# A change to a kernel

A Trainium2 kernel in raw Bass. Each change is traced through the code before it is run; then its result is given, and at the end why.

## The inputs

From the reference program:

~~~python
D_MODEL = 1024
BATCH = 1
SEQ = 1024
DEPTH = 2
N_MIXERS = 3
NORM_EPS = 1e-6
ROPE_THETA = 10000.0
RET_HEADS = 4
RET_QK_DIM = D_MODEL // RET_HEADS
RET_V_DIM = 2 * D_MODEL // RET_HEADS
RET_CHUNK = 128
LRU_WIDTH = -(-(4 * D_MODEL // 3) // 256) * 256
LRU_BLOCKS = 8
LRU_BLOCK_W = LRU_WIDTH // LRU_BLOCKS
LRU_C = 8.0
CONV_WIDTH = 4
SWA_HEAD_DIM = 64
SWA_Q_HEADS = D_MODEL // SWA_HEAD_DIM
SWA_KV_HEADS = 4
SWA_GROUP = SWA_Q_HEADS // SWA_KV_HEADS
SWA_WINDOW = 128
SWA_BLOCK = 128
FFN_HIDDEN = -(-(8 * D_MODEL // 3) // 256) * 256
N_RET = len(range(0, DEPTH, N_MIXERS))
N_LRU = len(range(1, DEPTH, N_MIXERS))
N_SWA = len(range(2, DEPTH, N_MIXERS))
kernel_name = 'hybrid_retention_rglru_swa_sink_decoder'
~~~

The reference program's inputs, by name, type and shape:

~~~text
x: float32 [1, 1024, 1024]
positions: int32 [1, 1024]
mix_norm: float32 [2, 1024]
ffn_norm: float32 [2, 1024]
final_norm: float32 [1024]
ret_w_in: float32 [1, 1024, 6144]
ret_w_out: float32 [1, 2048, 1024]
lru_w_in: float32 [1, 1024, 3072]
lru_conv_w: float32 [1, 4, 1536]
lru_conv_b: float32 [1, 1536]
lru_w_r: float32 [1, 8, 192, 192]
lru_b_r: float32 [1, 8, 192]
lru_w_i: float32 [1, 8, 192, 192]
lru_b_i: float32 [1, 8, 192]
lru_lambda: float32 [1, 1536]
lru_w_out: float32 [1, 1536, 1024]
swa_w_qkv: float32 [0, 1024, 1536]
swa_b_qkv: float32 [0, 1536]
swa_sinks: float32 [0, 16]
swa_w_out: float32 [0, 1024, 1024]
swa_b_out: float32 [0, 1024]
ffn_w_gu: float32 [2, 1024, 5632]
ffn_w_down: float32 [2, 2816, 1024]
~~~

## The kernel

This version passes the check below. Parts that the changes do not touch are left out, as marked.

~~~python
from collections import namedtuple
from contextlib import ExitStack
import concourse.bass as bass
from concourse import mybir
from concourse.alu_op_type import AluOpType as ALU
ACT = mybir.ActivationFunctionType
AX_X = mybir.AxisListType.X
F32 = mybir.dt.float32
F32R = mybir.dt.float32r
I32 = mybir.dt.int32
P = 128
D = 1024
S = 1024
KT = D // P
SB = S // P
BANK = 512
EPS = 1e-6
HEADS = 4
# ... lines 19 to 22 left out
GT = 3
# ... lines 24 to 28 left out
CHUNK, N_CHUNKS = 2, 4
ITEM = CHUNK * P
ITEMS = HEADS * N_CHUNKS
SCORES = [(1, P), (0, 2 * P)]
SCORE_N = 3 * P
KEYS_AT = (P, 0)
GATE_TILES = (1, 0, 2)
# ... lines 36 to 44 left out
H_Q11, H_T1, H_T3, H_T2, H_Q22, H_T4, H_Q21 = range(7)
H_OF = (H_Q11, H_T1, H_T3, H_T2, H_Q21, H_T4, H_Q22)
BANK_OF = (0, 1, 2, 3, 0, 1, 2)
PRODUCTS = 7
# ... lines 49 to 58 left out
D_TO = ((0, 0), (0, 0), (0, 1), (1, 1), (1, 1), (1, 0), (0, 1))
# ... lines 60 to 66 left out
IN_UNITS = 24
OUT_UNITS = 64
PROJECTED = 7 * IN_UNITS
RETENTION = Counts(PROJECTED, PROJECTED, 5 * IN_UNITS, 4 * IN_UNITS, IN_UNITS, 0, 0, 0, 0, 0, IN_UNITS // 2,
                   IN_UNITS // 2)
OUT = RETENTION.after(Counts(OUT_UNITS, OUT_UNITS, 0, 0, 0, 0, 0, 0, 0, 0, OUT_UNITS // 8, OUT_UNITS // 8))
NOTHING = Counts(*[0] * 12)
def counts(pairs, fours):
# ... lines 75 to 81 stand in the diff
def turned_no(r):
    return sum(IN_ORDER[i][0] in "qk" for i in range(r))
def plain_no(r):
    return r - turned_no(r)
def gate_no(r):
    return r - HEADS * 4
# ... lines 88 to 100 stand in the diff
NEXT_TO_LAST, LAST = counts(2, sum(GROUPS_OF_4)), counts(3, sum(GROUPS_OF_4))
END_1 = counts(4, sum(GROUPS_OF_4))
# ... lines 103 to 109 left out
PLACES_FIRST = [(u, p) for p in (0, 4, 1, 2, 3) for u in range(2)] + [(u, p) for u in range(2) for p in (5, 6)]
AT = {up: i for i, up in enumerate(PLACES)}
AT_FIRST = {up: i for i, up in enumerate(PLACES_FIRST)}
# ... lines 113 to 115 left out
FOUR = range(4)
HN_ACT = ([(w, k) for k in FOUR for w in ("Q11h", "q11")] + [(w, k) for k in FOUR for w in ("Q21h", "q21")]
          + [("T1h", 0), ("q12", 0), ("q12", 1), ("T1h", 1), ("T1h", 2), ("q12", 2), ("T1h", 3), ("q12", 3)]
          + [("T3h", k) for k in FOUR] + [("Q22h", k) for k in (0, 1, 3, 2)] + [("T2h", k) for k in FOUR]
          + [("T4h", k) for k in FOUR])
HN_DVE = ([("Q11l", k) for k in FOUR] + [("Q21l", k) for k in FOUR]
          + [("T1", k) for k in FOUR] + [("T1l", 0), ("T1l", 1), ("T3", 0), ("T1l", 2), ("T1l", 3)]
          + [("T3", k) for k in (1, 2, 3)] + [("T2", k) for k in (0, 1, 3, 2)] + [("Q22l", 0)] + [("T3l", k) for k in FOUR]
# ... lines 124 to 129 stand in the diff
    return (HT_BANK_RET if layer == RET else HT_BANK)[i]
BY_ACT, BY_DVE, LAST_BLOCK = (1, 3, 5), (0, 2, 4, 6), SB - 1
# ... lines 132 to 134 left out
C_MIX, C_FFN, C_CONV, C_CONVB, C_BR, C_BI, C_LAM = 0, 16, 32, 80, 92, 104, 116
class Tally:
    def __init__(self, sem):
        self.sem, self.base, self.n, self.turn, self.per = sem, 0, 0, None, 0
    def loop(self, turn, per):
        self.turn, self.per, self.start = turn, per, self.n
# ... lines 141 to 143 left out
        self.turn = None
# ... lines 145 to 150 left out
def build(nc, x, positions, mix_norm, ffn_norm, final_norm, ret_w_in, ret_w_out, lru_w_in, lru_conv_w,
# ... lines 152 to 154 left out
    with ctx:
        def sb(name, cols, dt=F32, stack=ctx):
            return stack.enter_context(nc.sbuf_tensor(name, [P, cols], dt))
        def sem(name):
            return ctx.enter_context(nc.semaphore(name))
        with ExitStack() as one:
            sb("below_item", 32, F32, one)
            iq_hi, iq_lo = sb("item_q_hi", 2 * ITEM, F32R, one), sb("item_q_lo", 2 * ITEM, F32R, one)
            ik_hi, ik_lo = sb("item_k_hi", 2 * ITEM, F32R, one), sb("item_k_lo", 2 * ITEM, F32R, one)
# ... lines 164 to 169 left out
        X = sb("residual", SB * D)
        R3 = sb("gate_buf", 8 * 512)
        ident = sb("ident", P)
        cols = sb("cols", P)
        gc_conv, gc_gate = sb("gc_conv", 24), sb("gc_gate", 24)
        ssq, rstd, invf, small = sb("ssq", 16), sb("rstd", 8), sb("invf", 1), sb("small", 72)
# ... lines 176 to 178 left out
        def over(kb, name, cols, dt=F32):
            with ExitStack() as one:
                if kb:
                    sb(f"below_{name}", int(kb * 256), F32, one)
                return sb(name, cols, dt, one)
        fa_hi, fa_lo = over(0, "f_act_hi", CT * S, F32R), over(32, "f_act_lo", CT * S, F32R)
        t_a, t_b = over(0, "h_sum_a", 4 * 512), over(32, "h_sum_b", 4 * 512)
        t_q = over(82, "h_q11", 4 * 512)
        f_raw, f_sum = over(12, "f_raw", 8 * 512), over(28, "f_sum", 2 * 512)
# ... lines 188 to 194 stand in the diff
        score, vec = over(168, "score", SCORE_N), over(168, "vec", P)
        pos = over(40, "pos", S, I32)
        ang, tmp, rs, rc = (X[:, i * S:(i + 1) * S] for i in (1, 2, 3, 4))
        rows_raw = (over(0, "rows_o", 4 * 512), over(32, "rows_g", 4 * 512))
# ... lines 199 to 206 left out
        H_hi, H_lo = over(56, "f_h_hi", PRODUCTS * 2048, F32R), over(112, "f_h_lo", PRODUCTS * 2048, F32R)
# ... lines 208 to 213 left out
        dk = sb("square", 640)
# ... lines 215 to 220 left out
        ps = ctx.enter_context(nc.psum_tensor("ps", [P, 8 * BANK], F32))
# ... lines 222 to 228 left out
        def item_rows(b, d, blk):
            c = d * ITEM + blk * P
            return b[0][:, c:c + P], b[1][:, c:c + P]
# ... lines 232 to 240 stand in the diff
        def out_ring(w):
            return wo[w % RING][0][:], wo[w % RING][1][:]
        def bank(e, a=0, n=BANK):
            return ps[:, (e % 8) * BANK + a:(e % 8) * BANK + a + n]
# ... lines 245 to 268 left out
        def xn_at(half, s):
            if s < 4:
                return r3(4 + s) if half == 0 else r3(s)
            return (xn_0, xn_1)[half][:, (s - 4) * 512:(s - 3) * 512]
# ... lines 273 to 278 stand in the diff
        def t_cut(k):
            return slice(k * 512, (k + 1) * 512)
# ... lines 281 to 288 left out
        def d_cut(form, j=None):
# ... lines 290 to 314 left out
        def r3(i, n=1):
            return R3[:, i * 512:(i + n) * 512]
# ... lines 317 to 320 left out
        x_in = [sem(f"x_in{i}") for i in range(SB)]
        vec_in, fn_in = sem("vec_in"), sem("fn_in")
        raw_in = [sem(f"raw_in{i}") for i in range(RING)]
        w_rounded, w_ready, w_begun = sem("w_rounded"), sem("w_ready"), sem("w_begun")
        ident_ready, vec_T, cols_ready = sem("ident_ready"), sem("vec_T"), sem("cols_ready")
        psum_full, psum_free = sem("psum_full"), sem("psum_free")
        dve_step, act_step = sem("dve_step"), sem("act_step")
        n_sq, n_sq_dve, n_var, n_root, n_rstd = (
            sem("n_sq"), sem("n_sq_dve"), sem("n_var"), sem("n_root"), sem("n_rstd"))
        xn_dve, xn_act, h_rounded = sem("xn_dve"), sem("xn_act"), sem("h_rounded")
        table_arg = sem("table_arg")
        pos_in, mask_in, decay_in, rope_in = sem("pos_in"), sem("mask_in"), sem("decay_in"), sem("rope_in")
        r_c11, r_sil, r_rope = sem("r_c11"), sem("r_sil"), sem("r_rope")
        r_spill = [sem("r_spill0"), sem("r_spill1")]
        r_qin, r_vin, r_ost = sem("r_qin"), sem("r_vin"), sem("r_ost")
        r_qh, r_qk, r_keys, r_scored = sem("r_qh"), sem("r_qk"), sem("r_keys"), sem("r_scored")
        r_kth, r_kt, r_mask, r_sch, r_sc = sem("r_kth"), sem("r_kt"), sem("r_mask"), sem("r_sch"), sem("r_sc")
# ... lines 338 to 344 stand in the diff
        f_mm, f_ev, f_t, f_sig = sem("f_mm"), sem("f_ev"), sem("f_t"), sem("f_sig")
        f_act, f_rounded, f_ready = sem("f_act"), sem("f_rounded"), sem("f_ready")
        f_s = sem("f_s")
        hn_full, hn_act, hn_dve, hn_pool = sem("hn_full"), sem("hn_act"), sem("hn_dve"), sem("hn_pool")
        hx_act, hx_dve = sem("hx_act"), sem("hx_dve")
        lam_e, lam_sp = sem("lam_e"), sem("lam_sp")
        wri_in, wri_zero, wri_round, wri_ready = (
            sem("wri_in"), sem("wri_zero"), sem("wri_round"), sem("wri_ready"))
        u_rounded, u_ready = sem("u_rounded"), sem("u_ready")
        gelu_done, gc_ready = sem("gelu_done"), sem("gc_ready")
        r_sig, i_sig, r_tanh, a_exp, t_root = (
            sem("r_sig"), sem("i_sig"), sem("r_tanh"), sem("a_exp"), sem("t_root"))
        l_scan, y_out, y_rounded, y_ready = (
            sem("l_scan"), sem("y_out"), sem("y_rounded"), sem("y_ready"))
# ... lines 359 to 361 left out
        def _(sp):
# ... lines 363 to 379 left out
            def in_rows(r):
                kind, h, i = IN_ORDER[r]
# ... lines 382 to 388 left out
            def spill(r):
# ... lines 390 to 392 left out
                kind = IN_ORDER[r][0]
# ... lines 394 to 417 left out
                return src[:, :, at:at + size].rearrange("d p n -> p d n")
            def load_qk(it):
# ... lines 420 to 425 stand in the diff
                    sp.dma_start(dst[:].rearrange("p (d n) -> p d n", d=2),
                                 tokens(in_dram[2 * r:2 * r + 2], 2, c * ITEM, ITEM)).then_inc(r_qin, 16)
            def load_v(it):
# ... lines 429 to 434 left out
                sp.dma_start(v_raw[:].rearrange("p (d n) -> p d n", d=4),
                             tokens(in_dram[2 * r:2 * r + 4], 4, c * ITEM, ITEM)).then_inc(r_vin, 16)
            def store_o(it):
                h, c = divmod(it, N_CHUNKS)
                sp.wait_ge(r_oc, 2 * it + 2)
                sp.dma_start(tokens(o_dram[4 * h:4 * h + 4], 4, c * ITEM, ITEM),
# ... lines 441 to 448 stand in the diff
                    sp.wait_ge(r_o, 2 * ITEMS)
                sp.wait_ge(r_ost, 16 * N_CHUNKS * (h + 1))
                r = in_no("g", h)
                spilled(r)
# ... lines 453 to 459 stand in the diff
                    sp.wait_ge(f_wready, PROJECTED - (0 if w >= 4 else PRODUCTS))
# ... lines 461 to 463 left out
            def x_again(half):
                for s in range(4 * half, 4 * half + 4):
                    sp.dma_start(X[:, s * D:(s + 1) * D], x[0, s * P:(s + 1) * P, :]).then_inc(x_back[half], 16)
            def retention():
# ... lines 468 to 479 left out
                sp.dma_start(mask[:], causal[:, 0:SCORE_N]).then_inc(mask_in, 16)
# ... lines 481 to 486 left out
                for r in range(2, IN_UNITS):
# ... lines 488 to 494 stand in the diff
                            in_weights(r + 2, PRODUCTS * (r + 1))
                        for it, part in PARTS.get(PRODUCTS * r + p, ()):
                            if part == 1 and it + 1 < ITEMS:
                                load_qk(it + 1)
                            if part == 3:
# ... lines 500 to 521 stand in the diff
            def ffn(layer):
# ... lines 523 to 626 left out
            for s in range(LAST_BLOCK):
# ... lines 628 to 631 left out
                sp.dma_start(out[0, s * P:(s + 1) * P, :], X[:, s * D:(s + 1) * D]).then_inc(out_done, 16)
            at = LAST_BLOCK * D
            sp.wait_ge(out_dve, len(BY_DVE) + 1)
            sp.dma_start(out[0, LAST_BLOCK * P:S, 0:512], X[:, at:at + 512]).then_inc(out_done, 16)
            sp.wait_ge(out_act, len(BY_ACT) + 1)
            sp.dma_start(out[0, LAST_BLOCK * P:S, 512:D], X[:, at + 512:at + D]).then_inc(out_done, 16)
            sp.wait_ge(out_done, 16 * (SB + 1))
        @block.gpsimd
        def _(pool):
            nc.gpsimd.memset(ident[:], 0.0).then_inc(ident_ready, 1)
# ... lines 642 to 649 stand in the diff
                cut = slice(slot * 512, (slot + 1) * 512)
                hi, lo = (w_hi[:, cut], w_lo[:, cut]) if place is None else place
                pool.wait_ge(raw_in[slot], loads)
                if used is not None:
# ... lines 654 to 698 left out
            def first_units(layer):
# ... lines 700 to 706 left out
                def seen(u, p):
                    pool.wait_ge(f_wready, units + AT_FIRST[u, p] + 1)
# ... lines 709 to 789 left out
                def seen(p, j):
                    pool.wait_ge(f_wready, units + 2 * p + j + 1)
# ... lines 792 to 891 left out
        def _(pe):
# ... lines 893 to 947 left out
            def norm_and_tile(u0, banks):
                e0 = JB_NORM[2]
                def transposes(i):
                    q, k = i // KT, i % KT
                    if i < 2:
                        pe.wait_ge(f_ev, d_ev(LAST_FOUR, D_A22, N2_BANKS[i]))
                    elif i < 6:
                        pe.wait_ge(f_ev, d_ev(LAST_FOUR, D_S4, N2_BANKS[i] - 4))
                    else:
                        pe.wait_ge(psum_free, e0 + i - 5)
                    if k % 4 == 0:
                        done = 4 * q + 2 * (k // 4) + 2
                        pe.wait_ge(xn_dve, done)
                        pe.wait_ge(xn_act, done)
                    for s in range(4):
                        c = (NORM_2[q] * 4 + s) * D + k * P
                        m = nc.tensor.transpose(nbank(i)[:, s * P:(s + 1) * P], xn[:, c:c + P], ident[:])
                    m.then_inc(psum_full, 1)
                def products(i):
                    q, k = i // KT, i % KT
                    hf = NORM_2[q]
# ... lines 969 to 984 left out
            def transposes(layer, i):
                turn, k = i // 4, i % 4
                hf, half = turn // 2, turn % 2
                n = 2 * layer + 1
                def left(what, of):
                    if what == "Q11":
                        pe.wait_ge(hn_act, hn_at(HN_ACT, "q11", of, layer))
                        pe.wait_ge(hn_dve, hn_at(HN_DVE, "Q11l", of, layer))
                    elif what == "Q21":
                        pe.wait_ge(hn_act, hn_at(HN_ACT, "q21", of, layer))
                        pe.wait_ge(hn_dve, hn_at(HN_DVE, "Q21l", of, layer))
                    else:
                        pe.wait_ge(hn_act, hn_at(HN_ACT, "q12", of, layer))
                        pe.wait_ge(hn_dve, hn_at(HN_DVE, "T1", of, layer))
                if layer == RET:
                    if (turn, k) == (1, 3):
                        left("Q11", 1)
                    elif turn == 2:
                        left("Q21", k)
                    elif turn == 3:
                        left(("Q12", "Q11", "Q11", "Q12")[k], (1, 2, 3, 2)[k])
                elif turn == 0:
                    pe.wait_ge(psum_free, by_halves(n, 1, k) + 1)
                elif turn == 1:
                    left("Q11", k)
                elif turn == 2 and k == 3:
                    left("Q21", 1)
# ... lines 1012 to 1020 stand in the diff
                                            xn_at(half, hf * 4 + s)[:, k * P:(k + 1) * P], ident[:])
                m.then_inc(hn_full, 1)
# ... lines 1023 to 1029 left out
            def product(n, u, p, at=AT, there=lambda k: None):
                j, form = at[u, p], H_OF[p]
# ... lines 1032 to 1046 left out
            def first_products(layer):
                n, which = FIRST[layer], 2 * layer + 1
                def seen(act_of=None, dve_of=None, pool_of=None):
                    if act_of is not None:
                        pe.wait_ge(hn_act, hn_at(HN_ACT, *act_of, layer))
                    if dve_of is not None:
                        pe.wait_ge(hn_dve, hn_at(HN_DVE, *dve_of, layer))
                    if pool_of is not None:
# ... lines 1055 to 1063 stand in the diff
                    for i in range(8, 12):
                        transposes(layer, i)
                    again(n, 1, 4)
                    product(n, 1, 4, AT_FIRST)
# ... lines 1068 to 1189 left out
            def in_product(r, p):
                j, form, before = PRODUCTS * r + p, H_OF[p], 0 if r == 2 else r - 1
# ... lines 1192 to 1209 left out
            def keys_and_scores(it):
# ... lines 1211 to 1215 left out
                    pe.wait_ge(r_c11, 2)
                pe.wait_ge(r_qk, 2 * it + 2)
# ... lines 1218 to 1226 stand in the diff
                    for d in range(2):
                        k_h, k_l = item_rows((ik_hi, ik_lo), d, blk)
                        q = slice(d * ITEM + blk * P, d * ITEM + blk * P + n)
                        m = three(bank(5, at, n), k_h, k_l, iq_hi[:, q], iq_lo[:, q], d == 0, d == 1)
                    at += n
                m.then_inc(r_scored, 1)
            def values_turned(it):
# ... lines 1234 to 1236 left out
                if c < N_CHUNKS - 1:
                    pe.wait_ge(r_kt, chunks_before(it) + 1)
# ... lines 1239 to 1274 left out
            def out_rows():
                last = IN_UNITS - 1
                for w in range(OUT_UNITS):
# ... lines 1278 to 1282 left out
                    for i in range(4):
# ... lines 1284 to 1288 left out
                        elif w == 16:
                            if i < 2:
                                pe.wait_ge(r_oc, 2 * ITEMS)
                            else:
                                pe.wait_ge(r_st, 2 * (N_CHUNKS - 1) * HEADS)
# ... lines 1294 to 1299 left out
                        elif w % 16 == 15:
                            m.then_inc(psum_full, 2 if i == 2 else 1)
                    for i in TURNS.get(w, ()):
                        transposes(0, i)
# ... lines 1304 to 1314 stand in the diff
                    for it, part in PARTS.get(PRODUCTS * r + p, ()):
                        if part == 0:
                            keys_and_scores(it)
                        elif part == 1:
# ... lines 1319 to 1421 left out
        def _(act):
            def full(e):
                act.wait_ge(psum_full, e + 1)
            def square_rows(s, half, into=None):
                c = s * D + half * 512
                into = r3(s) if into is None else into
                nc.scalar.activation(into, X[:, c:c + 512], ACT.Square,
                                     accum_out=ssq[:, half * 8 + s:half * 8 + s + 1]).then_inc(n_sq, 1)
# ... lines 1430 to 1438 left out
                def square(s, nh, at):
                    added(act, 2, nh, s)
                    if at >= SB:
                        act.wait_ge(n_sq, sq + s + 1)
                    square_rows(s, nh)
                def scaled(s, half):
                    c = s * D + half * 512
                    nc.scalar.activation(xn[:, c:c + 512], X[:, c:c + 512], ACT.Copy,
                                         scale=rstd[:, s:s + 1]).then_inc(xn_act, 1)
                def upper(i):
                    q, k = i // KT, i % KT
                    c = slice(k * S + NORM_2[q] * 512, k * S + (NORM_2[q] + 1) * 512)
                    full(JB_NORM[2] + i)
                    nc.scalar.activation(h_hi[:, c], nbank(i), ACT.Copy,
                                         scale=cols[:, C_MIX + 8 + k:C_MIX + 9 + k]).then_inc(h_rounded, 1)
# ... lines 1454 to 1516 left out
            def first_term(n, u, at=AT):
                act.wait_ge(f_mm, n.mm + at[u, 0] + 1)
                nc.scalar.activation(r3(u % 2), f_bank(u, 0), ACT.Copy).then_inc(f_t, 1)
# ... lines 1520 to 1538 left out
            def norm_by_halves_act(layer, ahead=lambda w: None):
# ... lines 1540 to 1543 left out
                def from_bank(out, i):
                    k, b = i % 4 + 4 * (i // 4 % 2), ht_bank(layer, i)
                    act.wait_ge(hn_full, fulls + i + 1)
                    nc.scalar.activation(out, ps[:, b * BANK:(b + 1) * BANK], ACT.Copy,
                                         scale=cols[:, g0 + k:g0 + k + 1]).then_inc(hn_act, 1)
                def from_sum(form, k, src, made):
                    act.wait_ge(hn_dve, hn_at(HN_DVE, made, k, layer))
                    nc.scalar.activation(H_hi[:, h_cut(form, k)], src[:, t_cut(k)], ACT.Copy).then_inc(hn_act, 1)
                def q_12(k):
                    act.wait_ge(hn_dve, hn_at(HN_DVE, "T1", k, layer))
# ... lines 1554 to 1557 left out
                def fourth(k):
                    act.wait_ge(hn_dve, hn_at(HN_DVE, "T2", k, layer))
# ... lines 1560 to 1573 stand in the diff
                    for s in range(4):
# ... lines 1575 to 1596 stand in the diff
                    q_12(0)
                    q_12(1)
                    from_sum(H_T1, 1, t_a, "T1")
                else:
# ... lines 1601 to 1605 left out
                    for half in range(2):
                        for s in range(4):
                            added(act, n, half, s)
                            if half:
                                act.wait_ge(n_sq, sq + s + 1)
# ... lines 1611 to 1689 left out
            def turn_table(i, out):
                act.wait_ge(table_arg, i + 1)
                act.wait_ge(hn_dve, hn_at(HN_DVE, "T4l", 3, RET))
                nc.scalar.activation(out[:], (rs, rc)[i], ACT.Sin).then_inc(rope_in, 1)
# ... lines 1694 to 1714 left out
            def item_squares(it):
                act.wait_ge(r_ost, 16 * it)
                for blk in range(CHUNK):
                    act.wait_ge(r_o, 2 * it + blk + 1)
                    nc.scalar.activation(o_raw[:, blk * 512:(blk + 1) * 512], bank(4 + blk), ACT.Square,
                                         scale=decayed(it, blk, 1), accum_out=ssq[:, blk:blk + 1]).then_inc(r_osq, 1)
# ... lines 1721 to 1732 left out
            def rows_upper(q):
                half, h = divmod(q, HEADS)
                act.wait_ge(r_gated, q + 1)
                act.wait_ge(f_mm, PROJECTED + 20 + 4 * h if half else PROJECTED - (0 if h >= 2 else 4))
                nc.scalar.activation(rows_hi[h][:], o_and_g(q)[0], ACT.Copy).then_inc(r_rh, 1)
            def out_round(w):
                if w == 0:
                    act.wait_ge(r_ot, 2 * ITEMS)
                    act.wait_ge(r_rope, 12 * 2 * HEADS)
                elif w == 1:
                    act.wait_ge(r_ost, 16 * ITEMS)
                elif w == 2:
                    act.wait_ge(f_mm, PROJECTED - 1)
                else:
                    act.wait_ge(f_mm, PROJECTED + w - 2)
                act.wait_ge(f_in[w % 8], 16 * (IN_UNITS // 2 + w // 8 + 1))
                nc.scalar.activation(out_ring(w)[0], f_in_raw(w % 8), ACT.Copy).then_inc(f_whi, 1)
            def projected():
# ... lines 1751 to 1756 left out
                for r in range(2, IN_UNITS):
                    kind = IN_ORDER[r][0]
                    for p in range(PRODUCTS):
                        j = PRODUCTS * r + p
                        if p == 0:
                            in_first_term(r)
# ... lines 1763 to 1770 stand in the diff
                            in_silu(r, E_T6, r3(r % 2), r3(5))
                        if p == 6 and kind == "g":
# ... lines 1773 to 1776 left out
                        for it, part in PARTS.get(j, ()):
# ... lines 1778 to 1781 left out
                            elif part == 2:
                                item_squares(it)
                            else:
# ... lines 1785 to 1795 stand in the diff
                    if w in ROWS_AT:
                        rows_upper(ROWS_AT[w])
                    out_round(w)
# ... lines 1799 to 1820 left out
            def ffn(layer):
# ... lines 1822 to 1862 left out
                def group(n, last=False):
# ... lines 1864 to 1878 left out
                    def upper(form, j):
                        act.wait_ge(f_act, n.act + 2 * (j if form == D_A11 else 2 + j) + 1)
                        nc.scalar.activation(fa_hi[:, d_cut(form, j)], act_at(j if form == D_A11 else 2 + j, 0),
                                             ACT.Copy).then_inc(f_rounded, 1)
# ... lines 1883 to 1999 left out
            def scaled(s, gained):
                act.wait_ge(n_rstd, norm_turns(4)[s][2])
                act.wait_ge(x_gained, BY_ACT.index(s) + 1 if s in BY_ACT else len(BY_ACT) + 1)
                out_x = X[:, s * D + (512 if s == LAST_BLOCK else 0):(s + 1) * D]
                nc.scalar.activation(out_x, gained, ACT.Copy, scale=rstd[:, s:s + 1]).then_inc(out_act, 1)
            load_sqrt()
            for s, _, turn in norm_turns(4):
# ... lines 2007 to 2009 left out
                nc.scalar.activation(R3[:, s % 4 * D:(s % 4 + 1) * D], X[:, s * D:(s + 1) * D], ACT.Square,
                                     accum_out=ssq[:, s:s + 1]).then_inc(n_sq, 1)
# ... lines 2012 to 2020 left out
        def _(dve):
            step = Tally(dve_step)
            def link(ins):
                step.up(ins)
                dve.wait_ge(dve_step, step.now())
            def full(e):
                dve.wait_ge(psum_full, e + 1)
            TT, TS, STT = nc.vector.tensor_tensor, nc.vector.tensor_scalar, nc.vector.scalar_tensor_tensor
# ... lines 2029 to 2062 left out
            def angles():
                dve.wait_ge(pos_in, 32)
                link(nc.vector.tensor_copy(tmp, pos[:]))
                link(TS(ang, tmp, invf[:], None, ALU.mult))
            def turns(unit):
                link(TS(tmp, ang, 1.0 / (6.283185307179586 * unit), None, ALU.mult))
                link(nc.vector.tensor_copy(turns_i[:], tmp))
            def whole_turns():
# ... lines 2071 to 2085 stand in the diff
                full(e)
                TT(X[:, c], bank(le), X[:, c], ALU.add).then_inc(psum_free, 1)
            def norm_by_halves(layer):
# ... lines 2089 to 2099 stand in the diff
                def adds(half, nh):
                    for i in range(4):
# ... lines 2102 to 2106 left out
                def seen(*what):
                    dve.wait_ge(hn_act, hn_at(HN_ACT, *what, layer))
                def from_bank(out, i, other):
                    k = i % 4 + 4 * (i // 4 % 2)
                    dve.wait_ge(hn_full, fulls + i + 1)
                    b = ht_bank(layer, i)
                    STT(out, ps[:, b * BANK:(b + 1) * BANK], cols[:, g0 + k:g0 + k + 1], other,
                        ALU.mult, ALU.subtract).then_inc(hn_dve, 1)
                def plain(form, k, i, upper):
                    seen(upper, k)
                    c = h_cut(form, k)
                    from_bank(H_lo[:, c], i, H_hi[:, c].bitcast(F32))
# ... lines 2119 to 2127 left out
                def t_4(k):
                    dve.wait_ge(hn_dve, hn_at(HN_DVE, "T2l", k, layer))
                    TT(t_a[:, t_cut(k)], t_a[:, t_cut(k)], r3(4 + k), ALU.subtract).then_inc(hn_dve, 1)
                def t_2(k):
                    dve.wait_ge(hn_dve, hn_at(HN_DVE, "T1l", k, layer))
                    from_bank(t_a[:, t_cut(k)], 12 + k, t_a[:, t_cut(k)])
                if layer == RET:
                    for s in range(4):
# ... lines 2136 to 2152 stand in the diff
                        adds(0, 1)
                    inverse_root(n, 0, 4, turn_a)
# ... lines 2155 to 2163 left out
                    for k in (2, 3):
                        plain(H_Q21, k, 4 + k, "q21")
                inverse_root(n, 4, SB, turn_b)
# ... lines 2167 to 2172 stand in the diff
                lower(H_T1, 1, t_a, "T1h")
                t_3(0)
                lower(H_T1, 2, t_a, "T1h")
                lower(H_T1, 3, t_a, "T1h")
# ... lines 2177 to 2242 left out
            def turned(r, first, end):
# ... lines 2244 to 2296 left out
            def item_outputs(it):
                dve.wait_ge(r_root, it + 1)
                nc.vector.reciprocal(rstd[:, 0:CHUNK], rstd[:, 0:CHUNK]).then_inc(r_recip, 1)
# ... lines 2300 to 2303 left out
                if it % N_CHUNKS < N_CHUNKS - 1:
                    for d in range(2):
                        n = 2 * chunks_before(it) + d + 1
                        dve.wait_ge(r_sth, n)
                        TT(half_of(st_lo, d), bank(6 + d), half_of(st_hi, d).bitcast(F32), ALU.subtract)\
# ... lines 2309 to 2328 stand in the diff
                        j = PRODUCTS * r + p
                        if p in (1, 2, 3):
                            in_sum(r, p - 1)
                        elif p == 4 and turn:
                            turned(r, 0, 2)
                        elif p == 5:
                            in_less(r, E_C21, j + 1)
                            if turn:
# ... lines 2337 to 2342 stand in the diff
                            if part == 0:
                                item_keys(it)
                            elif part == 1:
                                item_values(it)
                            elif part == 2:
                                item_outputs(it)
# ... lines 2349 to 2355 stand in the diff
                            elif p == 5:
                                rows_lower(0)
# ... lines 2358 to 2682 left out
    mask = np.concatenate([tri, tri, np.ones((P, 3 * P))], axis=1)
    return {"inv_freq": freq.reshape(P, 1).astype(np.float32), "causal": mask.astype(np.float32),
            "decay": table.astype(np.float32)}
def kernel(**inputs):
# ... lines 2687 to 2692 left out
    for name, a in {**given, **constants()}.items():
        arrays[f"in_{name}"] = a
        args.append(nc.dram_tensor(f"in_{name}", a.shape, mybir.dt.from_np(a.dtype), kind="ExternalInput").ap())
# ... lines 2696 to 2699 left out
~~~

## The check

Each version is built for the chip and then run in the instruction-level simulator with its race detector on. The run must end, and the outputs must be finite and agree with the reference within bounds. A version can fail by a data race, a semaphore race, a deadlock, NaN or inf, wrong values, a read of memory that it has not written, or a refusal by the build. The simulator fills memory that was never written with NaN and refuses most reads of bytes that still belong to an earlier tile.

## Change 1, to the kernel above

~~~diff
--- before.py
+++ after.py
@@ -75,7 +75,8 @@
     return Counts(*(o + p * pairs + f * fours for o, p, f in zip(OUT, OF_PAIR, OF_FOUR)))
 RET = -1
 FIRST = {RET: NOTHING, 0: counts(0, 0), 1: counts(1, GROUPS_OF_4[0])}
-IN_ORDER = ([(kind, h, i) for h in range(HEADS) for kind, i in (("v", 0), ("v", 1), ("q", 0), ("k", 0))]
+IN_ORDER = ([(kind, h, i) for h, kinds in ((0, "v"), (1, "v"), (0, "qk"), (1, "qk"), (2, "vqk"), (3, "vqk"))
+             for kind in kinds for i in ((0, 1) if kind == "v" else (0,))]
             + [("g", h, i) for h in range(HEADS) for i in range(2)])
 def in_no(kind, h, i=0):
     return IN_ORDER.index((kind, h, i))
@@ -88,13 +89,14 @@
 def in_ev(r, e):
     return (EV_FIRST.index((r, e)) if r < 2 else 5 * r + e) + 1
 ITEM_PARTS = 4
-FIRST_PART = 35
+FIRST_PART = 47
 PARTS = {}
 for m in range(ITEM_PARTS * ITEMS):
-    PARTS.setdefault(FIRST_PART + m * 19 // 10, []).append((m // ITEM_PARTS, m % ITEM_PARTS))
+    PARTS.setdefault(FIRST_PART + m * 16 // 9, []).append((m // ITEM_PARTS, m % ITEM_PARTS))
 def chunks_before(it):
     return it // N_CHUNKS * (N_CHUNKS - 1) + it % N_CHUNKS
 TURNS = {44: range(4), 51: range(4, 8)}
+ROWS_IN = (0, 1, 2, 0, 1, 0, 1, 0)
 ROWS_AT = {5: 2, 9: 3, 22: 4, 26: 5, 30: 6, 35: 7}
 END_0 = counts(1, GROUPS_OF_4[0])
 LAST_FOUR = counts(1, GROUPS_OF_4[0] - 1)
@@ -124,6 +126,8 @@
           + [("Q22l", 1), ("Q22l", 3)] + [("T2l", k) for k in FOUR] + [("Q22l", 2)]
           + [("T4", 0), ("T4", 1), ("T4l", 0), ("T4", 2), ("T4l", 1), ("T4", 3), ("T4l", 2), ("T4l", 3)])
 HX_DVE, HX_ACT = 12, 4
+HN_ACT_RET = ([("Q11h", k) for k in FOUR] + [("q11", 0), ("q11", 1)] + [("Q21h", k) for k in (0, 1, 2)]
+              + [("q11", 2), ("q11", 3), ("Q21h", 3)] + [("q21", k) for k in FOUR] + HN_ACT[16:])
 HT_BANK = (4, 5, 6, 7, 4, 5, 6, 7, 1, 2, 3, 5, 2, 6, 7, 3)
 HT_BANK_RET = (4, 5, 6, 7, 1, 2, 3, 5, 1, 2, 3, 5, 2, 6, 7, 3)
 def ht_bank(layer, i):
@@ -188,7 +192,7 @@
         wx = [(over(kb, f"f_last_hi{kb}", 512, F32R), over(kb + 2, f"f_last_lo{kb}", 512, F32R)) for kb in (8, 40)]
         act_12, act_22 = over(8, "f_act_12", 2 * 512), over(40, "f_act_22", 2 * 512)
         cos_t, sin_t = over(0, "cos", S), over(4, "sin", S)
-        rot, mask, ident_r = over(8, "rope_part", 512), over(10, "mask", SCORE_N), over(11.5, "ident_r", P, F32R)
+        rot, mask = over(8, "rope_part", 512), over(10, "mask", SCORE_N)
         q_raw, k_raw = over(32, "q_raw", 2 * ITEM), over(34, "k_raw", 2 * ITEM)
         v_raw, o_raw = over(36, "v_raw", 4 * ITEM), over(40, "o_raw", 4 * ITEM)
         o_part = over(36, "o_part", CHUNK * 512)
@@ -232,9 +236,10 @@
         def half_of(b, i):
             return b[:, i * 512:(i + 1) * 512]
         def o_and_g(q):
-            if q % 2 == 0:
+            if ROWS_IN[q] == 0:
                 return rows_raw[0][:], rows_raw[1][:]
-            return X[:, 4 * D:6 * D], X[:, 6 * D:8 * D]
+            at = 4 * D if ROWS_IN[q] == 1 else 0
+            return X[:, at:at + 2 * D], X[:, at + 2 * D:at + 4 * D]
         def row_form(h, k, i):
             c = slice(k * 512 + i * P, k * 512 + (i + 1) * P)
             return rows_hi[h][:, c], rows_lo[h][:, c]
@@ -273,6 +278,8 @@
         def by_halves(n, nh, s):
             return (JB_RET_END if n == 1 else JB_LRU_END) - 16 + s // 4 * 8 + nh * 4 + s % 4
         def hn_at(order, what, k, layer):
+            if layer == RET and order is HN_ACT:
+                order = HN_ACT_RET
             return (layer + 1) * len(order) + order.index((what, k)) + 1
         def h_cut(form, k):
             return slice(form * 2048 + k * 512, form * 2048 + (k + 1) * 512)
@@ -338,7 +345,7 @@
         r_vt, r_vh, r_v = sem("r_vt"), sem("r_vh"), sem("r_v")
         r_o, r_osq, r_root, r_recip, r_on = sem("r_o"), sem("r_osq"), sem("r_root"), sem("r_recip"), sem("r_on")
         r_s, r_sth, r_st, r_ot, r_oc = sem("r_s"), sem("r_sth"), sem("r_st"), sem("r_ot"), sem("r_oc")
-        r_rin, r_gated, r_rh, r_rl = [sem("r_rin0"), sem("r_rin1")], sem("r_gated"), sem("r_rh"), sem("r_rl")
+        r_rin, r_gated, r_rh, r_rl = [sem(f"r_rin{i}") for i in range(3)], sem("r_gated"), sem("r_rh"), sem("r_rl")
         x_back = [sem("x_back0"), sem("x_back1")]
         f_in = [sem(f"f_in{i}") for i in range(8)]
         f_summed, f_whi, f_wready = sem("f_summed"), sem("f_whi"), sem("f_wready")
@@ -420,6 +427,7 @@
                 h, c = divmod(it, N_CHUNKS)
                 if it:
                     sp.wait_ge(r_qk, 2 * it)
+                    sp.wait_ge(r_keys, chunks_before(it))
                 for kind, dst in (("q", q_raw), ("k", k_raw)):
                     r = in_no(kind, h)
                     spilled(r)
@@ -441,8 +449,8 @@
                              o_raw[:].rearrange("p (d n) -> p d n", d=4)).then_inc(r_ost, 16)
             def load_rows(q):
                 half, h = divmod(q, HEADS)
-                if q >= 2:
-                    sp.wait_ge(r_rl, q - 1)
+                if q >= 3:
+                    sp.wait_ge(r_rl, q - 1 if q > 4 else q - 2)
                 else:
                     sp.wait_ge(r_ot, 2 * ITEMS)
                     sp.wait_ge(r_rope, 12 * 2 * HEADS)
@@ -453,7 +461,7 @@
                 spilled(r + 1)
                 for src, dst in zip((o_dram[4 * h:4 * h + 4], in_dram[2 * r:2 * r + 4]), o_and_g(q)):
                     sp.dma_start(dst.rearrange("p (d n) -> p d n", d=4), tokens(src, 4, half * 512, 512))\
-                      .then_inc(r_rin[q % 2], 16)
+                      .then_inc(r_rin[ROWS_IN[q]], 16)
             def out_weight(w):
                 nh, k = w // 16 % 2, w % 16
                 if w < 8:
@@ -488,7 +496,7 @@
                     for p in range(PRODUCTS):
                         if p == 2 and r > 2:
                             spill(r - 1)
-                        if r == 4 and p == 3:
+                        if r == 6 and p == 2:
                             load_v(0)
                             load_qk(0)
                         if p == 5 and r + 2 < IN_UNITS:
@@ -500,22 +508,25 @@
                                 if it + 1 < ITEMS:
                                     load_v(it + 1)
                                 store_o(it)
-                        if r == IN_UNITS - 2 and p == 4:
+                        if r == IN_UNITS - 2 and p == 6:
                             load_rows(0)
                             load_rows(1)
-                            x_again(0)
+                            load_rows(2)
                         if r == IN_UNITS - 1 and p == 3:
                             for w in range(4):
                                 out_weight(w)
                 for w in range(4, 8):
                     out_weight(w)
                 spill(IN_UNITS - 1)
-                load_rows(2)
+                load_rows(3)
                 for w in range(8, OUT_UNITS):
-                    if w in (10, 12, 16, 32, 36):
-                        load_rows({10: 3, 12: 4, 16: 5, 32: 6, 36: 7}[w])
-                    if w == 44:
-                        sp.wait_ge(r_rl, 2 * HEADS)
+                    if w in (10, 18, 32, 36):
+                        load_rows({10: 4, 18: 5, 32: 6, 36: 7}[w])
+                    if w == 14:
+                        sp.wait_ge(r_rl, 3)
+                        x_again(0)
+                    if w == 42:
+                        sp.wait_ge(r_rl, 7)
                         x_again(1)
                     out_weight(w)
             retention()
@@ -642,8 +653,6 @@
             pool.wait_ge(ident_ready, 1)
             nc.gpsimd.affine_select(out=ident[:], in_=ident[:], compare_op=ALU.not_equal, fill=1.0, base=0,
                                     pattern=[[-1, P]], channel_multiplier=1).then_inc(ident_ready, 1)
-            pool.wait_ge(ident_ready, 2)
-            nc.gpsimd.tensor_copy(ident_r[:], ident[:]).then_inc(ident_ready, 1)
             def touch(col):
                 nc.gpsimd.tensor_tensor(small[:, 62:63], col, col, ALU.subtract)
             def split(slot, loads, u, used, place=None):
@@ -1012,9 +1021,13 @@
                 elif turn == 3:
                     left(("Q12", "Q21", "Q21", "Q12")[k], (1, 2, 3, 2)[k])
                 if k == 0:
-                    pe.wait_ge(hx_dve, (layer + 1) * HX_DVE + (4, 8, 10, 12)[turn])
-                    if hf:
-                        pe.wait_ge(hx_act, (layer + 1) * HX_ACT + (2, 4)[half])
+                    if layer == RET:
+                        pe.wait_ge(hx_dve, 2 * turn + 2)
+                        pe.wait_ge(hx_act, 2 * turn + 2)
+                    else:
+                        pe.wait_ge(hx_dve, 8 + layer * HX_DVE + (4, 8, 10, 12)[turn])
+                    if hf and layer != RET:
+                        pe.wait_ge(hx_act, 8 + layer * HX_ACT + (2, 4)[half])
                 b = ht_bank(layer, i)
                 for s in range(4):
                     m = nc.tensor.transpose(ps[:, b * BANK + s * P:b * BANK + (s + 1) * P],
@@ -1055,9 +1068,8 @@
                         pe.wait_ge(hn_pool, hn_at(HN_POOL, *pool_of, layer))
                 if layer == RET:
                     product(n, 0, 0, AT_FIRST, lambda k: seen(("Q11h", k), ("Q11l", k)))
-                    for i in range(4, 8):
-                        transposes(layer, i)
-                    seen(("q11", 3))
+                    transposes(layer, 7)
+                    seen(("q11", 0))
                     product(n, 1, 0, AT_FIRST)
                     again(n, 0, 4)
                     product(n, 0, 4, AT_FIRST, lambda k: seen(("Q21h", k), ("Q21l", k)))
@@ -1218,9 +1230,8 @@
                 if c < N_CHUNKS - 1:
                     for d in range(2):
                         for blk in range(CHUNK):
-                            (k_h, k_l), o = item_rows((ik_hi, ik_lo), d, blk), bank(4, (d * CHUNK + blk) * P, P)
-                            nc.tensor.matmul(o, k_h, ident_r[:], start=True, stop=False)
-                            m = nc.tensor.matmul(o, k_l, ident_r[:], start=False, stop=True)
+                            at = d * ITEM + blk * P
+                            m = nc.tensor.transpose(bank(4, (d * CHUNK + blk) * P, P), k_raw[:, at:at + P], ident[:])
                     m.then_inc(r_keys, 1)
                 at = 0
                 for blk, n in SCORES:
@@ -1304,11 +1315,10 @@
             pe.wait_ge(ident_ready, 2)
             pe.wait_ge(vec_in, 16 * 7)
             nc.tensor.transpose(ps[:, 0:P], vec[:], ident[:]).then_inc(vec_T, 1)
-            for i in range(4):
+            for i in range(7):
                 transposes(RET, i)
             pe.wait_ge(cols_ready, 1)
             first_products(RET)
-            pe.wait_ge(ident_ready, 3)
             for r in range(2, IN_UNITS):
                 for p in range(PRODUCTS):
                     in_product(r, p)
@@ -1560,14 +1570,16 @@
                     from_bank(H_hi[:, h_cut(H_Q22, k)], 12 + k)
                 def junk(s):
                     return t(s) if s < 3 else dk[:, 0:512]
+                def scaled(s, half):
+                    at = s * D + half * 512
+                    nc.scalar.activation(xn_at(half, s), X[:, at:at + 512], ACT.Copy,
+                                         scale=rstd[:, s:s + 1]).then_inc(hx_act, 1)
                 def scaled_last():
                     root(4, SB, turn_b)
                     act.wait_ge(n_rstd, turn_b)
                     for half in range(2):
-                        for s in (6, 7):
-                            at = s * D + half * 512
-                            nc.scalar.activation(xn_at(half, s), X[:, at:at + 512], ACT.Copy,
-                                                 scale=rstd[:, s:s + 1]).then_inc(hx_act, 1)
+                        scaled(6, half)
+                        scaled(7, half)
                 if layer == RET:
                     load_sqrt()
                     vectors_in()
@@ -1575,22 +1587,35 @@
                         act.wait_ge(x_in[s], 16)
                         square_rows(s, 0, junk(s))
                     root(0, 4, turn_a)
+                    act.wait_ge(n_rstd, turn_a)
+                    for half in range(2):
+                        scaled(2, half)
+                        scaled(3, half)
                     for j in range(3):
                         w_round_first(c, j)
                     act.wait_ge(cols_ready, 1)
                     act.wait_ge(n_sq, 4)
+                    def upper(form, i):
+                        from_bank(H_hi[:, h_cut(form, i % 4)], i)
+                    def plain(i):
+                        from_bank(t_q[:, t_cut(i)] if i < 4 else r3(i), i)
                     for k in FOUR:
-                        from_bank(H_hi[:, h_cut(H_Q11, k)], k)
-                        from_bank(t_q[:, t_cut(k)], k)
+                        upper(H_Q11, k)
+                    plain(0)
+                    plain(1)
+                    for k in (0, 1, 2):
+                        upper(H_Q21, 4 + k)
+                    plain(2)
+                    plain(3)
+                    upper(H_Q21, 7)
+                    first_term(c, 0, AT_FIRST)
+                    for s in (6, 7):
+                        act.wait_ge(x_in[s], 16)
+                        square_rows(s, 0, t_b[:, t_cut(s - 4)])
                     for k in FOUR:
-                        from_bank(H_hi[:, h_cut(H_Q21, k)], 4 + k)
-                        from_bank(r3(4 + k), 4 + k)
-                    first_term(c, 0, AT_FIRST)
+                        plain(4 + k)
                     unit(3)
                     first_term(c, 1, AT_FIRST)
-                    for s in range(4, SB):
-                        act.wait_ge(x_in[s], 16)
-                        square_rows(s, 0, t_b[:, t_cut(s - 4)])
                     scaled_last()
                     act.wait_ge(n_sq, SB)
                     from_sum(H_T1, 0, t_a, "T1")
@@ -1763,8 +1788,8 @@
                         if j + 3 < PROJECTED:
                             act.wait_ge(f_mm, j + 1)
                             tile_round(NOTHING, j + 3)
-                        if r == 2 and p in (1, 2):
-                            turn_table(p - 1, (sin_t, cos_t)[p - 1])
+                        if r == 3 and p in (2, 3):
+                            turn_table(p - 2, (sin_t, cos_t)[p - 2])
                         if p == 4 and kind in "vg":
                             in_first_quarter(r)
                         if p == 5 and kind == "g":
@@ -1785,11 +1810,14 @@
                                 item_turned(it)
                                 if it + 1 < ITEMS:
                                     item_rounded(it + 1)
-                        if r == IN_UNITS - 1 and p in (3, 5):
-                            rows_upper(p // 2 - 1)
-                        if r == IN_UNITS - 1 and p == 5:
-                            out_round(0)
-                            out_round(1)
+                        if r == IN_UNITS - 1:
+                            if p == 3:
+                                rows_upper(0)
+                            elif p == 4:
+                                out_round(0)
+                                out_round(1)
+                            elif p == 5:
+                                rows_upper(1)
                 out_round(2)
             def out_ahead(end, done=[3]):
                 for w in range(done[0], end):
@@ -2071,15 +2099,31 @@
                 link(nc.vector.tensor_copy(tmp, turns_i[:]))
             def less(i, unit):
                 link(STT(ang, tmp, -parts[i] * unit, ang, ALU.mult, ALU.add))
-            def turn_arguments():
-                turns(1.0)
-                whole_turns()
-                for i in range(3):
-                    less(i, 1.0)
-                TS(rs, ang, 3.1415925, -3.1415925, ALU.min, ALU.max).then_inc(table_arg, 1)
-                dve.wait_ge(table_arg, 1)
-                link(STT(rc, rs, -1.0, rs, ALU.mult, ALU.max))
-                TS(rc, rc, -1.0, 1.5707963267948966, ALU.mult, ALU.add).then_inc(table_arg, 1)
+            def turn_arguments(r, p):
+                if (r, p) == (2, 0):
+                    angles()
+                elif (r, p) == (2, 1):
+                    turns(4096.0)
+                elif (r, p) == (2, 2):
+                    whole_turns()
+                    less(0, 4096.0)
+                elif (r, p) == (2, 3):
+                    less(1, 4096.0)
+                    less(2, 4096.0)
+                elif (r, p) == (2, 4):
+                    turns(1.0)
+                elif (r, p) == (2, 5):
+                    whole_turns()
+                    less(0, 1.0)
+                elif (r, p) == (2, 6):
+                    less(1, 1.0)
+                    less(2, 1.0)
+                elif (r, p) == (3, 0):
+                    TS(rs, ang, 3.1415925, -3.1415925, ALU.min, ALU.max).then_inc(table_arg, 1)
+                elif (r, p) == (3, 1):
+                    dve.wait_ge(table_arg, 1)
+                    link(STT(rc, rs, -1.0, rs, ALU.mult, ALU.max))
+                    TS(rc, rc, -1.0, 1.5707963267948966, ALU.mult, ALU.add).then_inc(table_arg, 1)
             link(nc.vector.memset(eps, EPS))
             def add(e, le, s, nh):
                 c = slice(s * D + nh * 512, s * D + (nh + 1) * 512)
@@ -2089,11 +2133,12 @@
                 g0 = C_MIX if layer == RET else C_FFN + layer * 8
                 fulls, n = 16 * (layer + 1), 0 if layer == RET else 2 * layer + 1
                 (_, _, turn_a), (_, _, turn_b) = norm_turns(n)
-                def square(s):
+                def square(s, half=1):
                     dve.wait_ge(x_in[s], 16)
-                    c = s * D + 512
-                    STT(t_a[:, t_cut(s % 4)], X[:, c:c + 512], 1.0, X[:, c:c + 512], ALU.mult, ALU.mult,
-                        accum_out=ssq[:, 8 + s:9 + s]).then_inc(n_sq_dve, 1)
+                    c = s * D + half * 512
+                    junk = t_a[:, t_cut(s % 4)] if half else t_b[:, t_cut(s % 4)]
+                    STT(junk, X[:, c:c + 512], 1.0, X[:, c:c + 512], ALU.mult, ALU.mult,
+                        accum_out=ssq[:, half * 8 + s:half * 8 + s + 1]).then_inc(n_sq_dve if half else n_sq, 1)
                 def scaled(half, s):
                     c = s * D + half * 512
                     TS(xn_at(half, s), X[:, c:c + 512], rstd[:, s:s + 1], None, ALU.mult).then_inc(hx_dve, 1)
@@ -2136,17 +2181,21 @@
                         square(s)
                     inverse_root(n, 0, 4, turn_a)
                     for half in range(2):
-                        for s in range(4):
+                        for s in range(2):
                             scaled(half, s)
                     dve.wait_ge(vec_T, 1)
                     nc.vector.tensor_copy(cols[:], ps[:, 0:P]).then_inc(cols_ready, 1)
+                    square(4)
+                    square(4, 0)
                     dve.wait_ge(cols_ready, 1)
                     for k in FOUR:
-                        plain(H_Q11, k, k, "q11")
+                        plain(H_Q11, k, k, "Q11h")
+                    square(5)
+                    square(5, 0)
+                    square(6)
+                    square(7)
                     for k in FOUR:
-                        plain(H_Q21, k, 4 + k, "q21")
-                    for s in range(4, SB):
-                        square(s)
+                        plain(H_Q21, k, 4 + k, "Q21h")
                 else:
                     if layer == 1:
                         adds(0, 0)
@@ -2167,6 +2216,8 @@
                 for half in range(2):
                     for s in (4, 5):
                         scaled(half, s)
+                if layer == RET:
+                    seen("q21", 3)
                 for k in FOUR:
                     t_1(k)
                 lower(H_T1, 0, t_a, "T1h")
@@ -2309,20 +2360,14 @@
                             .then_inc(r_st, 1)
             def rows_gated(q):
                 o, g = o_and_g(q)
-                dve.wait_ge(r_rin[q % 2], 32 * (q // 2 + 1))
+                dve.wait_ge(r_rin[ROWS_IN[q]], 32 * ROWS_IN[:q + 1].count(ROWS_IN[q]))
                 TT(o, o, g, ALU.mult).then_inc(r_gated, 1)
             def rows_lower(q):
                 dve.wait_ge(r_rh, q + 1)
                 TT(rows_lo[q % HEADS][:], o_and_g(q)[0], rows_hi[q % HEADS][:].bitcast(F32), ALU.subtract)\
                     .then_inc(r_rl, 1)
             def projected():
-                angles()
-                turns(4096.0)
-                whole_turns()
-                for i in range(3):
-                    less(i, 4096.0)
                 first_pair_up()
-                turn_arguments()
                 for r in range(2, IN_UNITS):
                     turn = IN_ORDER[r][0] in "qk"
                     for p in range(PRODUCTS):
@@ -2337,6 +2382,7 @@
                                 turned(r, 2, 6)
                         elif p == 6:
                             in_less(r, E_C12, j + 1)
+                        turn_arguments(r, p)
                         if j == FIRST_PART - 1:
                             item_lower(0)
                         for it, part in PARTS.get(j, ()):
@@ -2349,7 +2395,9 @@
                             elif it + 1 < ITEMS:
                                 item_lower(it + 1)
                         if p == 6 and turn:
-                            turned(r, 6, 12)
+                            turned(r, 6, 9)
+                        if p == 0 and IN_ORDER[r - 1][0] in "qk":
+                            turned(r - 1, 9, 12)
                         if r == IN_UNITS - 1:
                             if p in (2, 3):
                                 rows_gated(p - 2)
~~~

### Trace

1. Hunks in order.
- `IN_ORDER` becomes r0-1 v0, r2-3 v1, r4 q0, r5 k0, r6 q1, r7 k1, r8-11 v2 v2 q2 k2, r12-15 v3 v3 q3 k3, r16-23 g.
- `PARTS`: start 47, slope 16/9. `ROWS_IN` gives three row buffers.
- `HN_ACT_RET`: new `hn_act` order for RET, used by `hn_at`.
- `ident_r` and its third `ident_ready` go.
- `o_and_g`: buffer 1 is X[4D:8D], buffer 2 is X[0:4D]; three `r_rin`.
- `load_qk` waits on `r_keys`; `load_rows`, `x_again` and first loads move.
- PE: RET `hx_dve`/`hx_act` counts; transposes 4-6 early; keys transposed from `k_raw` into bank 4.
- ACT: RET scaling of s=2,3, new `from_bank` order, squares 6,7 only; `turn_table` at r=3; `out_round(0,1)` at p=4.
- DVE: `turn_arguments` spread over r=2,3; squares (4,0),(5,0) on `n_sq`; `plain` waits on Q11h/Q21h; `seen("q21", 3)`; `turned` split.

2. `hx` counts. RET: DVE scales s=0,1 then s=4,5 per half, 8 in all; ACT scales s=2,3 then s=6,7, 8 in all. PE waits 2,4,6,8 on both for turns 0-3. Later layers start from base 8 on both, which agrees. `xn_at(0,2)` is r3(6) and `xn_at(1,2)` is r3(2); ACT waits `n_rstd >= turn_a` before reading `rstd`.

3. `HN_ACT_RET` positions: Q11h 1-4, q11 0,1 at 5,6, Q21h 0-2 at 7-9, q11 2,3 at 10,11, Q21h 3 at 12, q21 at 13-16. The ACT code issues exactly that order; length 16 plus `HN_ACT[16:]` keeps `len(order)`.

4. Banks of the first eight transposes. `HT_BANK_RET` gives i=0..3 banks 4,5,6,7 and i=4..7 banks 1,2,3,5. i=4,5,6 use fresh banks. i=7 reuses bank 5 behind `left("Q11", 1)`: `hn_act >= 6` and Q11l 1. ACT reaches 6 without PE's later work, so no cycle.

5. Do ACT and DVE read one bank together? Before, DVE's `plain(H_Q11, k, k, "q11")` waited for ACT's second and last read of bank 4+k. Now `seen("Q11h", k)` waits only for the first. For k=0, DVE's STT from bank 4 starts at `hn_act >= 1`. ACT's `plain(0)`, number 5, reads bank 4 again through `from_bank`, whose only wait is `act.wait_ge(hn_full, fulls + i + 1)`, already met. No `hn_dve` wait stands before `plain(0)` or `plain(1)`. DVE is also delayed by `square(4)` and `square(4, 0)` placed between the `cols` copy and `plain`, while ACT, released by the same `cols_ready`, runs four copies and arrives at bank 4. The two reads are unordered and close in time. The Trainium skill, "PSUM — Partial Sum Buffer", states that a ScalarE read against a VectorE read of one bank and quadrant raises `PSUM_COLLISION` and returns wrong data. All 128 partitions are read by both. The same holds for banks 5,6,7 (q11 1-3) and for banks 1,2,3,5 (Q21l against q21).

6. Is bank 0 safe under `seen(("q11", 0))`? `product(n, 0, 0)` uses `BANK_OF[0] = 0`. DVE read `ps[:, 0:P]` for `cols`; `pe.wait_ge(cols_ready, 1)` precedes `first_products`. `product(n, 1, 0)` waited on q11 3 before and on q11 0 now, consistent with a target of bank 4, whose Q11l 0 read was waited for in the first product. `f_bank` is left out, so this goes no further.

7. `n_sq` now has two producers. ACT gives 1-4 (s=0..3), DVE gives (4,0) and (5,0), ACT gives s=6,7. DVE's `square(4, 0)` follows `inverse_root(n, 0, 4, turn_a)`, whose body is left out; if it waits `n_sq >= 4` on DVE, the four ACT increments precede DVE's. ACT's own `act.wait_ge(n_sq, 4)` comes after `cols_ready >= 1`, and DVE's increment to 5 follows the `cols` copy with no link to that ACT wait. The value can move from 4 to 5 around that wait, though all four ACT squares are then complete. `n_sq >= 8` needs every increment. An intermediate wait of 6 or 7 would be ambiguous; none is printed for RET. This is a lesser suspicion of a semaphore race.

8. Junk targets. DVE `square(4)` writes t_a cut 0, which `square(0)` wrote; `inverse_root` lies between. `square(4,0)`, `(5,0)` write t_b cuts 0,1; ACT's s=6,7 write cuts 2,3, disjoint. ACT's `junk(s)` is `t(s)`, left out; those writes completed at `n_sq = 4`.

9. `plain(4 + k)` on ACT writes r3(4..7), which is xn for half 0, s<4. PE read it in turn 0; `hn_full >= 5` covers that. DVE `t_1` reads q11 data after `seen("q21", 3)` (16). Ordered.

10. `k_raw` read by PE. `keys_and_scores(it)` waits `r_qk >= 2it+2`, which follows the rounding of the loaded data. `load_qk(it+1)` waits `r_keys >= chunks_before(it+1)`: it=0 gives 1, it=2 gives 3, it=3 gives `chunks_before(4) = 3`, matching no key transposes for c=3. fp32 `k_raw`, fp32 `ident` and fp32 PSUM match the other transposes. Closed by that wait.

11. Item schedule. m=0 at j=47 (r=6, p=5), after `load_qk(0)` at r=6,p=2 and `spill(5)` there. `load_qk(4)` at m=13, j=70 (r=10), needs r6,r7: spilled. `load_qk(8)` at m=29, j=98 (r=14), needs r11: spilled. `load_qk(12)` at m=45, j=127 (r=18), needs r15: spilled. Last m=63 at j=159 (r=22, p=5), before `load_rows` at p=6. `turned(r-1, 9, 12)` runs at p=0 of the next r, before `spill(r-1)` at p=2; r=15 finishes at r=16. At r=2, `IN_ORDER[1]` is v. Buffer reuse inside `turned` for r4→r5 is left out; parts 9-12 still precede the next `turned(r, 0, 2)` at p=4.

12. Row buffers. q=3 (buffer 0, after q0) waits `r_rl >= 1`; q=4 (1, after q1) 2; q=5 (0, after q3) 4; q=6 (1, after q4) 5; q=7 (0, after q5) 6. `x_again(0)` overwrites buffer 2 after `r_rl >= 3`; `x_again(1)` overwrites buffer 1 after 7 (q6). `load_rows(2)` into X[0:4D] overlaps ang, tmp, rs; it waits `r_rope >= 96`, after the tables. `r_rin` targets: buffer 0 at 32,64,96,128, buffer 1 at 32,64,96, buffer 2 at 32. Consistent. `load_rows(2)` needs g of head 2 (r20,21), spilled by r=22,p=2.

13. Rope. `table_arg` 1 and 2 come at (3,0),(3,1); ACT reads at (3,2),(3,3); the first `turned` is r=4. `link` orders each DVE step.

14. Forecast. The counts, row buffers and schedule close. The earliest fault is step 5: ACT's `plain(0)` and DVE's Q11l 0 read PSUM bank 4 with nothing ordering them, in the first norm, repeated on seven more bank uses. The shared `n_sq` of step 7 ranks second, since its waits are met by determinate sets. A PSUM bank conflict is the expected first failure, with the reservation that both accesses are reads.

Verdict before the run: it fails with a data race (chance of passing: 42 in 100).

### Result

The version failed with a data race.

~~~text
PsumBankConflict: PSUM bank conflict (core 0): Activation READ(ps) and the earlier DVE READ(ps) both use PSUM bank 4, partitions 0-31, and nothing orders them: the earlier instruction is DVE instruction #15 and engine Activation is only synchronized with DVE instructions through #12.
Prior Instruction I-16499 : DVE TensorScalarPtr wait:S[hn_full]>=1 out=[dt.float32r@f_h_lo_set:[[14336, 128], [1, 512]]] in=[dt.float32@ps_set+2048:[[4096, 128], [1, 512]], dt.float32@cols_set:[[128, 128], [1, 1]], dt.float32@f_h_hi_set:[[14336, 128], [1, 512]]] op0=AluOpType.mult reverse0=False op1=AluOpType.subtract reverse1=False apply_transpose=False is_tensor_scalar_addr=False is_scalar_tensor_tensor=True is_tensor_tensor_scan=False negate_second_output=False  update:S[hn_dve]++1
Current Instruction I-13086 : ACT Activation wait:S[hn_full]>=1 out=[dt.float32@h_q11_set:[[2048, 128], [1, 512]]] in=[dt.float32@ps_set+2048:[[4096, 128], [1, 512]], 0, dt.float32@cols_set:[[128, 128], [1, 1]], 0] func=ActivationFunctionType.Copy  update:S[hn_act]++1
~~~

## Trying a fix

Step 5 found this: DVE #15 is Q11l 0 reading bank 4 (`ps_set+2048`), and Activation's read into `h_q11` is `plain(0)`; Activation knows DVE only through #12. Each ACT `plain` needs the matching Q11l or Q21l count on `hn_dve`, keeping DVE's early start.

~~~diff
--- before.py
+++ after.py
@@ -1599,4 +1599,5 @@
                         from_bank(H_hi[:, h_cut(form, i % 4)], i)
                     def plain(i):
+                        act.wait_ge(hn_dve, hn_at(HN_DVE, "Q11l" if i < 4 else "Q21l", i % 4, layer))
                         from_bank(t_q[:, t_cut(i)] if i < 4 else r3(i), i)
                     for k in FOUR:
~~~

Each bank now gets ACT's upper, DVE's lower, then ACT's plain copy. The waits are 1 to 4 for Q11l and 5 to 8 for Q21l. No cycle appears: Q11l needs only Q11h, and all Q21h copies precede `plain(4)`. Transpose 7 still gets its bank after `q11` 1 and Q11l 1. The remaining risk is a second fault in left-out lines, such as the split `turned` or the shared `n_sq`. Chance of passing: 85 in 100.

The patched version passed the check.

The run confirms the added wait, a real order that cures the fault; no chip was used. It gives up ACT's freedom to make its second read of a bank before DVE's read; ACT's upper copy still reads first. The other seven pairs were not tested alone. "Q11l needs only Q11h" is too narrow: DVE also waits on `cols_ready` and `hn_full`; neither closes a cycle through `plain`. The named risks in left-out lines were guesses.

## Why change 1 failed

The deciding rule is in the message and in the Trainium skill, "PSUM — Partial Sum Buffer": two engines may not access one bank and quadrant at once, reads against reads included. Before the change, DVE's wait on "q11" or "q21" put it behind ACT's last read of the bank.

A chip would be harmed whenever the reads overlap: that page reports `PSUM_COLLISION` and wrong data.

The trace in hindsight. The forecast was right, and step 5, which decided it, holds: it named the exact pair and bank. Two side remarks are loose: in step 8, `junk(3)` is `dk[:, 0:512]`, not `t(3)`, and in step 13 the wait on `table_arg`, not `link`, orders `rc` after `rs`.

The result settles step 14's reservation: unordered reads of one bank are reported. The shared `n_sq` of step 7 stands unchanged in the patched version, which passed. An increment that a `wait_ge` did not count is safe when it is ordered after the increments that the wait counted; DVE's later increments are likely so ordered, through `inverse_root`.

Several steps rested on left-out lines: step 6 on `f_bank`, step 7 on `inverse_root`, step 8 on `t(s)`, step 10 on the `r_qk` increments, and steps 11 and 12 on `spill`, `turned` and the `r_rope` increments.

To carry over. When a wait between any two of TensorE, ScalarE and VectorE is moved to an earlier count or removed, list every access each engine makes to the PSUM bank involved and check that each cross-engine pair in the same bank and quadrant is ordered, reads against reads included.
